# A change to a kernel

A Trainium2 kernel in raw Bass. Each change is traced through the code before it is run; then its result is given, and at the end why.

## The inputs

From the reference program:

~~~python
D_MODEL = 1024
BATCH = 1
SEQ = 512
DEPTH = 2
DEC_BATCH = 8
DEC_SEQ = 8
PAST_LEN = 2048
PAGE_SIZE = 128
N_A = DEPTH // 2
N_B = DEPTH - N_A
CONV_WIDTH = 31
D_FF = 4 * D_MODEL
PLE_DIM = 256
N_HEADS = 8
QK_NOPE = 128
QK_ROPE = 64
V_HEAD = 128
KV_LORA = 512
Q_LORA = 768
ROPE_THETA = 10000.0
Q_BLOCK = 128
EPS = 1e-6
SM_SCALE = (QK_NOPE + QK_ROPE) ** -0.5
kernel_name = 'yoco_conformer_mla_decoder_step'
_drawn_inputs = setup_inputs
def setup_inputs(seed: int = 0) -> dict:
    key = jax.random.key(seed)
    ks = iter(jax.random.split(key, 48))
    def nrm(shape, scale):
        return jax.random.normal(next(ks), shape, jnp.float32) * scale
    def gain(shape):
        return 1.0 + nrm(shape, 0.05)
    n_pages = PAST_LEN // PAGE_SIZE
    n_used = DEC_BATCH * n_pages
    n_phys = n_used + n_used // 4
    page_table = jax.random.permutation(next(ks), n_phys)[:n_used].reshape(DEC_BATCH, n_pages).astype(jnp.int32)
    return {
        'x_prompt': nrm((BATCH, SEQ, D_MODEL), 1.0),
        'x_sample': nrm((DEC_BATCH, DEC_SEQ, D_MODEL), 1.0),
        'state_conv': nrm((N_A, DEC_BATCH, CONV_WIDTH - 1, D_MODEL), 1.0),
        'cache_kv_latent': nrm((n_phys, PAGE_SIZE, KV_LORA), 1.0),
        'cache_k_rope': nrm((n_phys, PAGE_SIZE, QK_ROPE), 1.0),
        'page_table': page_table,
        'p_prompt': nrm((DEPTH, BATCH, SEQ, PLE_DIM), 1.0),
        'p_sample': nrm((DEPTH, DEC_BATCH, DEC_SEQ, PLE_DIM), 1.0),
        'norm_mix_pre': gain((DEPTH, D_MODEL)),
        'norm_mix_post': gain((DEPTH, D_MODEL)),
        'norm_ff_pre': gain((DEPTH, D_MODEL)),
        'norm_ff_post': gain((DEPTH, D_MODEL)),
        'conv_pw1': nrm((N_A, D_MODEL, 2 * D_MODEL), D_MODEL ** -0.5),
        'conv_dw': nrm((N_A, CONV_WIDTH, D_MODEL), CONV_WIDTH ** -0.5),
        'conv_dw_bias': nrm((N_A, D_MODEL), 0.01),
        'conv_ln_g': gain((N_A, D_MODEL)),
        'conv_ln_b': nrm((N_A, D_MODEL), 0.01),
        'conv_pw2': nrm((N_A, D_MODEL, D_MODEL), D_MODEL ** -0.5),
        'kv_in_norm': gain((D_MODEL,)),
        'w_dkv': nrm((D_MODEL, KV_LORA + QK_ROPE), D_MODEL ** -0.5),
        'kv_norm': gain((KV_LORA,)),
        'w_uk': nrm((KV_LORA, N_HEADS, QK_NOPE), KV_LORA ** -0.5),
        'w_uv': nrm((KV_LORA, N_HEADS, V_HEAD), KV_LORA ** -0.5),
        'w_dq': nrm((N_B, D_MODEL, Q_LORA), D_MODEL ** -0.5),
        'q_norm': gain((N_B, Q_LORA)),
        'w_uq': nrm((N_B, Q_LORA, N_HEADS * (QK_NOPE + QK_ROPE)), Q_LORA ** -0.5),
        'w_o': nrm((N_B, N_HEADS * V_HEAD, D_MODEL), (N_HEADS * V_HEAD) ** -0.5),
        'w_up': nrm((DEPTH, D_MODEL, D_FF), D_MODEL ** -0.5),
        'w_down': nrm((DEPTH, D_FF, D_MODEL), D_FF ** -0.5),
        'ple_proj': nrm((DEPTH, PLE_DIM, D_MODEL), PLE_DIM ** -0.5),
        'ple_gate': nrm((DEPTH, D_MODEL, D_MODEL), D_MODEL ** -0.5),
    }
def setup_inputs(seed=0):
    import zlib
    import numpy as np
    out = dict(_drawn_inputs(seed))
    spreads = {}
    factors = {'conv_dw_bias': 2.947, 'conv_ln_b': 6.042}
    for name, (base, spread) in spreads.items():
        noise = np.random.default_rng([zlib.crc32(name.encode()), seed]).standard_normal(out[name].shape)
        drawn = base * np.exp(spread * noise) if base else spread * noise
        out[name] = __import__('jax').numpy.asarray(drawn.astype(out[name].dtype))
    for name, factor in factors.items():
        out[name] = (out[name] * factor).astype(out[name].dtype)
    return out
~~~

## The kernel

This version passes the check below. Parts that the changes do not touch are left out, as marked.

~~~python
from contextlib import ExitStack
import numpy as np
import concourse.bass as bass
from concourse import mybir
F32 = mybir.dt.float32
F32R = mybir.dt.float32r
I32 = mybir.dt.int32
ACT = mybir.ActivationFunctionType
ALU = mybir.AluOpType
AX = mybir.AxisListType
P = 128
D = 1024
# ... lines 13 to 16 left out
NS, TQ = 8, 8
# ... lines 18 to 28 left out
NCH = FF // P // FC
PLE = 256
NH, DN, DR, DV = 8, 128, 64, 128
CL, QL = 512, 768
PAGES, PAGE = 16, 128
EPS = 1e-6
SCALE = (DN + DR) ** -0.5
NEG = -1e30
RING, WRING = 4, 4
SLOT = 4 * (CL + DR)
# ... lines 39 to 41 left out
VW = VP + NS * VSQ
class Order:
    def __init__(self, keys):
        self.at = {k: n + 1 for n, k in enumerate(keys)}
    def __call__(self, *key):
        return self.at[key]
PHASES = [("pw1", 8, KT, 2, 2), ("pw2", 4, KT, 2, 1), ("ffa", 4 * NCH, 0, 0, 1), ("pw2b", 4, KT, 2, 1),
          ("ple0", 1, 2, 8, 1), ("ffb", 4 * NCH, 0, 0, 1), ("gate0", 4, KT, 2, 1), ("dkv", 3, KT, 2, (1, 1, 2)), ("dq", 3, KT, 2, 1),
          ("uq", 6, QL // P, 2, (2, 2, 2, 2, 4, 4)), ("kvh", 4, CL // P, 0, 2), ("cache", 1, 0, 0, 0), ("wo", 2, KT, 2, 1), ("uv", 2, CL // P, 0, 1),
          ("wob", 2, KT, 2, 1),
          ("mlp1", 4 * NCH, 0, 0, 1), ("ple1", 1, 2, 8, 1), ("gate1", 4, KT, 2, 1)]
RAW0, DENSE0, UNIT0, UNITS = {}, {}, {}, {}
PARTS, KIND = [], []
_d = _u = 0
for _n, _s, _k, _t, _parts in PHASES:
    RAW0[_n], DENSE0[_n], UNIT0[_n] = len(PARTS), _d, _u
# ... lines 58 to 81 left out
PART0, PART_AT = [], []
for _d, (_g, _k, _j) in enumerate(DENSE):
    PART0.append(len(PART_AT))
    PART_AT += [(_d, _q) for _q in range(1 if (_k, _j) == ("dkv", 2) else 2)]
PART0.append(len(PART_AT))
# ... lines 87 to 101 left out
def used_by():
    last = {}
    for p, tiles in TILES.items():
        for n, (_, j, t) in enumerate(tiles):
            d = DENSE0[p] + j
            last[d, t * (PART0[d + 1] - PART0[d]) // slab_tiles(p, j)] = UNIT0[p] + n + 1
    for p in ("ffa", "ffb"):
        for at, (kind, c, n) in enumerate(FF_UNITS):
            s, q = divmod(n, 2) if kind == "U" else (n // 4, n % 4 // 2)
            last[DENSE0[p] + FF_SLABS.index((kind, c, s)), q] = UNIT0[p] + at + 1
    for c in range(NCH):
        for n in range(8):
            last[DENSE0["mlp1"] + 4 * c + n % 4 // 2, n % 2] = UNIT0["mlp1"] + 24 * c + n + 1
        for n in range(16):
            last[DENSE0["mlp1"] + 4 * c + 2 + n % 8 // 4, n % 4 // 2] = UNIT0["mlp1"] + 24 * c + 8 + n + 1
# ... lines 117 to 119 left out
STATS = [("x0", KT), ("lv", KT), ("y0", KT), ("x1", KT), ("m0", KT), ("x2", KT), ("ck", CL // P), ("cq", QL // P),
# ... lines 121 to 154 left out
GAINS = [("mix_pre0", KT), ("mix_pre1", KT), ("mix_post0", KT), ("mix_post1", KT), ("ff_pre0", KT), ("ff_pre1", KT),
         ("ff_post0", KT), ("ff_post1", KT), ("dw_bias", KT), ("ln_g", KT), ("ln_b", KT), ("kv_in", KT),
         ("kv_norm", CL // P), ("q_norm", QL // P)]
# ... lines 158 to 177 left out
def decoder_step(nc, io):
    with ExitStack() as ctx:
        def sb(name, shape, dt=F32):
            return ctx.enter_context(nc.sbuf_tensor(name, shape, dt))
        def sem(name):
            return ctx.enter_context(nc.semaphore(name))
        PS = ctx.enter_context(nc.psum_tensor("bank", [P, 8, 512], F32))
        bank = [PS[:, i, :] for i in range(8)]
        X = sb("X", [P, KT, T])
        AH, AL = sb("AH", [P, KT, T], F32R), sb("AL", [P, KT, T], F32R)
# ... lines 188 to 191 left out
        BH, BL = sb("BH", [P, FC, T], F32R), sb("BL", [P, FC, T], F32R)
        Y = sb("Y", [P, KT, T])
        with nc.sbuf_tensor("HELD", [P, RING * SLOT + 2 * WRING * WPART], F32) as HELD:
            pass
        RAW = sb("RAW", [P, RING, SLOT])
        WH, WL = sb("WH", [P, WRING, WPART], F32R), sb("WL", [P, WRING, WPART], F32R)
        R1 = sb("R1", [P, 2, H])
        with nc.sbuf_tensor("LATENTS", [P, 4 * TP], F32) as LATENTS:
            pass
        R2 = sb("R2", [P, 2, H])
        acc, sq = sb("acc", [P, 2, H]), sb("sq", [P, 2, H])
        scaled, prod = sb("scaled", [P, 2, H]), sb("prod", [P, 2, H])
        root = sb("root", [P, 2, H])
        ident, ones = sb("ident", [P, P]), sb("ones", [P, P])
        gains = sb("gains", [P, NG])
        taps = sb("taps", [P, KT, CW])
        eps = sb("eps", [P, 1])
        tiny = sb("tiny", [P, 8])
        with nc.sbuf_tensor("MORE", [P, 5 * PLE + 4 * WPART], F32R) as MORE:
            pass
        S = sb("S", [P, 8064])
# ... lines 213 to 227 left out
        QLAT = S[:, 2880:4928].rearrange("p (s c q) -> p s c q", s=NS, c=4)
# ... lines 229 to 236 left out
        LATS = LATENTS[:, :].rearrange("p (c h s t) -> p c h s t", c=4, h=NH, s=NS)
# ... lines 238 to 249 left out
        hi_done, lo_done, pe_read_raw = sem("hi_done"), sem("lo_done"), sem("pe_read_raw")
        unit_done, bank_free = sem("unit_done"), sem("bank_free")
        consts, ones_set, vecs, x_in = sem("consts"), sem("ones_set"), sem("vecs"), sem("x_in")
# ... lines 253 to 259 left out
        SG = NS // 2 * (CW - 1)
# ... lines 261 to 305 left out
            return 4 * h + m
        read_before = {"sw": "pw1", "kv": "gate0", "mx": "dkv", "cq": "dq", "ff1": "wob"}
        gain_of = {"x0": "mix_pre0", "ff0": "ff_pre0", "g0": None, "kv": "kv_in", "mx": "mix_pre1",
                   "cq": None, "ff1": "ff_pre1", "g1": None, "sw": None}
        tokens = [(b * P, P) for b in range(4)] + [(TP, TS)]
        SLABS = {n: s for n, s, *_ in PHASES}
        KR_STEP = 7
        SM = Order([("mask",), ("new_top",)] + [(w, j) for j in range(2) for w in ("top", "bias")] + [("sum", j) for j in range(2)])
        NSM = len(SM.at)
        UNITS2 = 2 * NS
        CHUNKS = 3
        OUTS = 3
        MERGES = 5
        Q4_PARTS = 18
        UNIT_PAGES = 8 * CL
        ROPES = [HELD[:, 4 * UNIT_PAGES:4 * UNIT_PAGES + 8 * DR], HELD[:, 4 * UNIT_PAGES + 8 * DR:4 * UNIT_PAGES + 16 * DR],
                 S[:, 2304:2816], S[:, 6720:7232]]
        def half_pages(u, s):
            a = (u + 1) % 4 * UNIT_PAGES + s * 4 * CL
            return HELD[:, a:a + 4 * CL]
        def unit_ropes(u):
            return ROPES[u % 4]
        kvt_done, kvt_used, key_halves = sem("kvt_done"), sem("kvt_used"), sem("key_halves")
        v_mm, v_used, uk_mm, uk_used, ql_mm, ql_used = (sem("v_mm"), sem("v_used"), sem("uk_mm"), sem("uk_used"),
                                                        sem("ql_mm"), sem("ql_used"))
        s_mm, s_masked, s_max, s_exp, s_rec, p_ready = (sem("s_mm"), sem("s_masked"), sem("s_max"), sem("s_exp"),
# ... lines 332 to 342 stand in the diff
            sem("new_mm"), sem("csn_set"), sem("sm_step"), sem("exp_done"), sem("spt_mm"),
            sem("spt_c"), sem("out_mm"), sem("lat_out"))
        out_done = sem("out_done")
        dve_step, dup_set, zeroed = sem("dve_step"), sem("dup_set"), sem("zeroed")
# ... lines 347 to 411 stand in the diff
                return RAW[:, g % RING, a:b]
            def free(g, i=0):
                kind, j = KIND[g - RING]
                if kind == "cache":
                    sp.wait_ge(unit_read, UNITS2)
                    return
                if kind == "uv":
                    sp.wait_ge(uv_mm, 4 * j + 4)
                    return
                if kind == "kvh":
                    sp.wait_ge(pe_read_raw, j + 1)
                sp.wait_ge(lo_done, PART0[DENSE0[kind] + j + 1])
            def dense(phase, w, kt, n, first=0):
                for j in range(SLABS[phase]):
                    g = RAW0[phase] + j
                    free(g)
                    sp.dma_start(slot(g, 0, kt * n).rearrange("p (k n) -> p k n", k=kt),
                                 w.rearrange("(k p) n -> p k n", p=P)[:, :, (first + j) * n:(first + j + 1) * n])\
                        .then_inc(landed[g % RING], 16)
            def mlp(layer, phase):
                up = io["w_up"][layer].rearrange("(k p) (c n) -> p c k n", p=P, n=256)
                down = io["w_down"][layer].rearrange("(c k p) n -> p c k n", p=P, k=FC)
                g0, d0 = RAW0[phase], DENSE0[phase]
                with sp.Fori(0, NCH) as i:
                    for j in range(RING):
                        g = g0 + j
                        dst = slot(g, 0, WSLOT)
                        sp.wait_ge(lo_done, PART0[d0 + j - RING + 1] + 2 * RING * i)
                        sp.wait_ge(ones_set, 1)
                        if j < 2:
                            sp.dma_start(dst.rearrange("p (c k n) -> p c k n", c=1, k=KT),
                                         up[:, bass.ds(2 * i + j, 1)]).then_inc(landed[g % RING], 16)
                        else:
                            n = (j - 2) * 512
                            sp.dma_start(dst.rearrange("p (c k n) -> p c k n", c=1, k=FC),
                                         down[:, bass.ds(i, 1), :, n:n + 512]).then_inc(landed[g % RING], 16)
# ... lines 448 to 501 left out
            for j in range(3):
# ... lines 503 to 508 left out
                else:
                    for c in range(2):
                        sp.dma_start(slot(g, 0, KT * P).rearrange("p (k n) -> p k n", k=KT)[:, :, 64 * c:64 * c + 64],
                                     wk[:, :, CL:CL + DR]).then_inc(landed[g % RING], 16)
# ... lines 513 to 516 left out
            for j in range(6):
# ... lines 518 to 520 left out
                heads, e0, e1 = ((2 * j, 2 * j + 1), 0, DN) if j < 4 else (range(4 * (j - 4), 4 * (j - 4) + 4), DN, DN + DR)
# ... lines 522 to 524 left out
            for j in range(4):
                g = RAW0["kvh"] + j
# ... lines 527 to 535 left out
            sp.wait_ge(unit_read, UNITS2 - 2)
            dense("wo", io["w_o"][0], KT, 256)
            sp.wait_ge(unit_read, UNITS2)
# ... lines 539 to 589 left out
        def part_width(d):
            kt, n = slab_shape(*DENSE[d][1:])
            return kt, n // (PART0[d + 1] - PART0[d])
        def raw_part(d, q):
            g, kind, j = DENSE[d]
            if kind == "kvh":
# ... lines 596 to 599 left out
        spare = PART0[DENSE0["mlp1"]]
# ... lines 601 to 612 left out
        def split_part(t, d, q):
            room = part_room(t, PART0[d] + q)
            if DENSE[d][1] == "kvh":
# ... lines 616 to 618 left out
        def prev(order, key, back):
            n = order.at[key] - back
            return next((k for k, v in order.at.items() if v == n), None)
        def used_at(d, q):
            _, kind, j = DENSE[d]
            if kind == "kvh":
                return (v_mm, j + 1) if q else (kvt_done, 2 * j + 2)
            return unit_done, USED_BY[d, q]
        @block.scalar
        def _(act):
            def hi_part(w):
# ... lines 630 to 635 left out
                if DENSE[d][1] == "wo":
                    act.wait_ge(unit_read, UNITS2 - 1)
                nc.scalar.activation(split_part(WH, d, q), raw_part(d, q), ACT.Copy).then_inc(hi_done, 1)
            def hi(d):
                for w in range(PART0[d], PART0[d + 1]):
                    hi_part(w)
            part = [PART0[DENSE0["pw2"] + 2]]
# ... lines 643 to 651 left out
            def root_of(st, h):
# ... lines 653 to 663 left out
                before = [k for k in ROOT.at if k[1] == h and ROOT(*k) < ROOT(st, h)]
# ... lines 665 to 701 left out
            act.wait_ge(ones_set, 3)
# ... lines 703 to 745 left out
            def gather_state(m):
# ... lines 747 to 750 left out
                nc.scalar.activation(state_in[:, m % 2, :].rearrange("p (s j) -> p s j", s=NS),
                                     V[:, m, VP:VW].rearrange("p (s c) -> p s c", s=NS)[:, :, TQ:VSQ], ACT.Copy)\
# ... lines 753 to 767 left out
            def history(r):
                act.wait_ge(history_turned, r + 1)
                for i in range(2):
                    nc.scalar.activation(V[:, 2 * r + i, VP:VW].rearrange("p (s c) -> p s c", s=NS)[:, :, 0:CW - 1],
                                         bank[5][:, 2 * SG * i:2 * SG * i + 2 * SG].rearrange("p (s c) -> p s c", s=NS),
# ... lines 773 to 1078 left out
            def kv_output(j):
# ... lines 1080 to 1083 left out
                nc.scalar.activation(kv_stage[0:n, 0:CL], bank[4][0:n, 0:CL], ACT.Copy).then_inc(kv_staged, 1)
                nc.scalar.activation(kv_stage[0:n, CL:CL + DR], bank[5][0:n, 0:DR], ACT.Copy).then_inc(kv_staged, 1)
                act.wait_ge(kv_staged, 2 * j + 2)
                for a, b, prompt, sample in ((0, CL, "new_kv_prompt", "new_kv_sample"),
                                             (CL, CL + DR, "new_kr_prompt", "new_kr_sample")):
# ... lines 1089 to 1099 left out
            def head_keys(hd):
                act.wait_ge(kvt_done, hd + 1)
                if hd:
                    act.wait_ge(s_mm, 4 * hd)
# ... lines 1104 to 1112 left out
            def pt(hd, qb):
                n = 4 * hd + qb
                act.wait_ge(pt_mm, n + 1)
                if qb == 0 and hd:
                    act.wait_ge(pv_mm, hd)
# ... lines 1118 to 1123 left out
            def head_out(hd):
                act.wait_ge(pv_mm, hd + 1)
# ... lines 1126 to 1149 left out
            def weights(u):
                i, j = divmod(u, 2)
# ... lines 1152 to 1161 left out
            def turned_weights(u):
                act.wait_ge(spt_mm, u + 1)
                if u:
                    act.wait_ge(unit_read, u)
# ... lines 1166 to 1170 left out
            nc.scalar.activation(CSN[0:64], bank[2][0:64, 0:CL], ACT.Copy).then_inc(csn_set, 1)
            for i in range(NS):
# ... lines 1173 to 1179 left out
            weigh(NS - 1)
# ... lines 1181 to 1188 left out
            def output(n):
                act.wait_ge(y_turned, n + 1)
                if PIECES[n][0] == 4:
                    act.wait_ge(lo_done, PART0[DENSE0["gate1"] + 1])
# ... lines 1193 to 1208 left out
        def _(pool):
            def lo_part(w):
                d, q = PART_AT[w]
                pool.wait_ge(hi_done, w + 1)
                if DENSE[d][1] == "wo":
                    pool.wait_ge(unit_read, UNITS2 - 1)
# ... lines 1215 to 1220 left out
                nc.gpsimd.tensor_tensor(dst, src, hi, ALU.subtract).then_inc(lo_done, 1)
            def lo(d):
                for w in range(PART0[d], PART0[d + 1]):
                    lo_part(w)
            part = [PART0[DENSE0["pw2"] + 2]]
# ... lines 1226 to 1240 left out
            nc.gpsimd.memset(ones[:], 1.0 / D).then_inc(ones_set, 1)
            nc.gpsimd.memset(eps[:], EPS).then_inc(ones_set, 1)
            nc.gpsimd.memset(V[:, :, 0:CW - 1], 0.0).then_inc(ones_set, 1)
# ... lines 1244 to 1247 left out
            pool.wait_ge(lo_done, 2)
            lo(1)
            def gated_rows(m, h):
                pool.wait_ge(gate_sig, 2 * m + h + 1)
                if h == 0:
                    nc.gpsimd.tensor_tensor(V[:, m, CW - 1:CW - 1 + H], scaled[:, 0, :], prod[:, 0, :], ALU.mult)\
                        .then_inc(v_done, 1)
                    return
                nc.gpsimd.tensor_tensor(V[:, m, CW - 1 + H:VP], scaled[:, 1, 0:TP - H], prod[:, 1, 0:TP - H],
                                        ALU.mult).then_inc(v_done, 1)
                nc.gpsimd.tensor_tensor(
                    V[:, m, VP:VW].rearrange("p (s c) -> p s c", s=NS)[:, :, CW - 1:VSQ],
                    scaled[:, 1, TP - H:H].rearrange("p (s c) -> p s c", s=NS),
                    prod[:, 1, TP - H:H].rearrange("p (s c) -> p s c", s=NS), ALU.mult).then_inc(v_done, 1)
# ... lines 1262 to 1264 left out
            for m in range(KT):
# ... lines 1266 to 1272 left out
                if m < KT - 1:
                    gated_rows(m + 1, 0)
                    lo_part(PART0[m + 3])
                    gated_rows(m + 1, 1)
                    lo_part(PART0[m + 3] + 1)
# ... lines 1278 to 1393 left out
            lo_next(3)
            for h, m in tiles_of("ck"):
                add("ck", h, m)
            lo_next(4)
            for h in range(2):
                for m in range(2):
                    add("cq", h, m)
            for m in range(2, 6):
                add("cq", 0, m)
            lo_next()
            add("cq", 1, 2)
            lo_next()
            for m in range(3, 6):
                add("cq", 1, m)
            lo_next(2)
            pool.wait_ge(ck_val, 8)
            nc.gpsimd.tensor_copy(CS[:, :, :], CK[:, :, TP:T]).then_inc(cs_done, 1)
            pool.wait_ge(cs_done, 1)
            nc.gpsimd.memset(KRZ[0][DR:P], 0.0).then_inc(key_halves, 1)
            pool.wait_ge(key_halves, 1)
            rest = part[0] + 20
            lo_next(PART0[DENSE0["kvh"]] + 2 - part[0])
            pool.wait_ge(lo_done, part[0])
            pool.wait_ge(rope_step, 4)
            nc.gpsimd.tensor_copy(KRZ[0][0:DR], KR[0:DR, 0:TP]).then_inc(key_halves, 1)
            pool.wait_ge(kv_turned, 5)
# ... lines 1420 to 1425 stand in the diff
                dst = Q4[1 if i else 0]
                for d in range(4):
                    for m in range(4):
                        a = (m + d) % 4
                        nc.gpsimd.tensor_copy(dst[32 * a:32 * a + 32, 4 * m:4 * m + 4], QLAT[32 * m:32 * m + 32, i])\
                            .then_inc(q4_staged, 1)
# ... lines 1432 to 1445 stand in the diff
                nc.gpsimd.tensor_copy(QS[:, 0:4, :], QLAT[:, i]).then_inc(qs_set, 1)
                for r in range(2):
                    nc.gpsimd.tensor_copy(QS[:, 4 + r, :], QRS[r][:, 64 * i:64 * i + 64]).then_inc(qs_set, 1)
                pool.wait_ge(q4_staged, Q4_PARTS * (i + 1))
# ... lines 1450 to 1455 stand in the diff
            for _ in range(3):
                pool.sem_inc(qs_set, 1)
            lo_next(rest - part[0])
            after_mixer("y1")
            mlp(1)
        @block.vector
        def _(dve):
            steps = [0]
            def link(ins):
                steps[0] += 1
                ins.then_inc(dve_step, 1)
                dve.wait_ge(dve_step, steps[0])
            def lo(v, h, m, src):
                dve.wait_ge(a_hi, A(v, h, m))
                g = gain_of[v]
                if g:
                    nc.vector.scalar_tensor_tensor(out=half(AL, m, h), in0=src, scalar=gain(g, m),
                                                   in1=half(AH, m, h).bitcast(F32), op0=ALU.mult, op1=ALU.subtract)\
                        .then_inc(a_lo, 1)
                else:
                    nc.vector.tensor_tensor(half(AL, m, h), src, half(AH, m, h).bitcast(F32), ALU.subtract)\
                        .then_inc(a_lo, 1)
            def row(st, h):
                dve.wait_ge(sum_done, SUM(st, h))
                f = R1[:, h, :]
                if st in ("m0", "m1"):
                    link(nc.vector.tensor_tensor(acc[:, h, :], f, f, ALU.mult))
                    f = acc[:, h, :]
                link(nc.vector.tensor_tensor(R2[:, h, :], f, f, ALU.mult))
                nc.vector.tensor_tensor(root[:, h, :], bank[4 + h][:, 0:H], R2[:, h, :], ALU.mult).then_inc(row_step, 1)
            def rstd(st, h):
                dve.wait_ge(root_done, ROOT(st, h))
                if st in SCALED_BY_INPUT:
                    link(nc.vector.reciprocal(root[:, h, :], root[:, h, :]))
                    f = acc[:, h, :] if st in ("m0", "m1") else R1[:, h, :]
                    nc.vector.tensor_tensor(rstd_row(st, h), root[:, h, :], f, ALU.mult).then_inc(rstd_done, 1)
# ... lines 1492 to 1494 left out
            def update(st, h, post, v, first=0, last=KT + 1):
                def scaled_by_rstd(m):
                    if m >= 2:
                        dve.wait_ge(x_done, XU(st, h, m - 2))
                    nc.vector.scalar_tensor_tensor(out=scaled_tile_of(st, h, m), in0=half(Y, m, h), scalar=gain(post, m),
                                                   in1=rstd_row(st, h), op0=ALU.mult, op1=ALU.mult).then_inc(y_scaled, 1)
# ... lines 1501 to 1521 left out
            def weight_lo(w):
                d, q = PART_AT[w]
                dve.wait_ge(hi_done, w + 1)
                nc.vector.tensor_tensor(split_part(WL, d, q), raw_part(d, q), split_part(WH, d, q).bitcast(F32),
                                        ALU.subtract).then_inc(lo_done, 1)
            def scaled_rows(m, h):
                for t, buf in enumerate((scaled, prod)):
# ... lines 1529 to 1532 left out
                    nc.vector.tensor_tensor(buf[:, h, :], bank[n][:, 0:H], R1[:, h, :], ALU.mult).then_inc(bank_free, 1)
            def convolve(m, first, last):
# ... lines 1535 to 1538 left out
                for c in range(first, last):
                    dst, src, w = chain[c % 2], V[:, m, c:c + H], taps[:, m, c:c + 1]
                    if c == 0:
                        nc.vector.tensor_scalar(dst, src, w, gain("dw_bias", m), ALU.mult, ALU.add).then_inc(conv_step, 1)
                    elif c == 1:
                        nc.vector.tensor_scalar(dst, src, w, None, ALU.mult).then_inc(conv_step, 1)
                    else:
                        dve.wait_ge(conv_step, c - 1 + CWV * m)
                        nc.vector.scalar_tensor_tensor(out=dst, in0=src, scalar=w, in1=dst, op0=ALU.mult, op1=ALU.add)\
# ... lines 1548 to 1562 left out
            late = [0]
            def conv_late_taps(n):
                if late[0] == 0:
                    dve.wait_ge(history_copied, KT)
                for x in range(late[0], min(late[0] + n, KT * CW)):
                    m, c = divmod(x, CW)
                    w = taps[:, m, c:c + 1]
                    for part in range(2):
                        if part == 0:
                            run, src, out = bank[6][:, 0:TP - H], V[:, m, H + c:TP + c], Y[:, m, H:TP]
                        else:
                            run = bank[6][:, TP - H:H].rearrange("p (s t) -> p s t", s=NS)
                            src = V[:, m, VP:VW].rearrange("p (s c) -> p s c", s=NS)[:, :, c:c + TQ]
                            out = Y[:, m, TP:T].rearrange("p (s t) -> p s t", s=NS)
                        if 2 * x + part >= 2:
                            dve.wait_ge(conv_late, 2 * x + part - 1)
                        if c == 0:
                            nc.vector.tensor_scalar(run, src, w, gain("dw_bias", m), ALU.mult, ALU.add)\
                                .then_inc(conv_late, 1)
                        else:
                            nc.vector.scalar_tensor_tensor(out=run if c < CW - 1 else out, in0=src, scalar=w, in1=run,
                                                           op0=ALU.mult, op1=ALU.add).then_inc(conv_late, 1)
                late[0] += n
# ... lines 1586 to 1623 left out
            def scaled_tile(h, m):
# ... lines 1625 to 1627 left out
                nc.vector.tensor_tensor(z_slot(h, m), half(Y, m, h), rstd_row("lv", h), ALU.mult)\
# ... lines 1629 to 1644 left out
            def u_square(phase, c, n):
                at = (0 if phase == "ffa" else 4 * NCH) + 4 * c + n + 1
                ring = R1 if phase == "ffa" else RS
                dve.wait_ge(relu_done, at)
                dve.wait_ge(u_lo, at)
                nc.vector.tensor_tensor(prod[:, n % 2, :], ring[:, n % 2, :],
                                        bank[(UNIT0[phase] + FF_AT["U", c, n]) % BANKS][:, 0:H], ALU.mult)\
# ... lines 1652 to 1753 left out
            def mlp(layer):
                post, v, sty, stx, st = (f"mix_post{layer}", f"ff{layer}", f"y{layer}", f"x{2 * layer + 1}", f"m{layer}")
                u0, b0 = UNIT0[f"mlp{layer}"], UP * NCH * layer
                def u_square(c, n):
                    dve.wait_ge(relu_done, b0 + n + 1 + UP * c)
                    dve.wait_ge(u_lo, b0 + n + 1 + UP * c)
                    nc.vector.tensor_tensor(prod[:, n % 2, :], R1[:, n % 2, :], bank[(u0 + n) % BANKS][:, 0:H],
                                            ALU.mult).then_inc(bank_free, 1)
# ... lines 1762 to 1825 left out
            def gate(layer, first, last):
                for n, (h, m) in list(enumerate(GATE_ORDER))[first:last]:
                    dve.wait_ge(sig_done, 16 * layer + n + 1)
                    nc.vector.tensor_tensor(R1[:, n % 2, :], prod[:, n % 2, :], half(E, m, h), ALU.mult)\
# ... lines 1830 to 1862 left out
            link(nc.vector.tensor_tensor(KR, KR, r1, ALU.mult))
# ... lines 1864 to 1871 left out
            def ck_value(h):
                dve.wait_ge(rstd_done, RSTD("ck", h))
                for m in range(4):
                    nc.vector.scalar_tensor_tensor(out=half(CK, m, h), in0=half(CK, m, h), scalar=gain("kv_norm", m),
                                                   in1=rstd_row("ck", h), op0=ALU.mult, op1=ALU.mult).then_inc(ck_val, 1)
# ... lines 1877 to 1881 left out
            def cq_value(h, m):
                if h or m > 1:
                    dve.wait_ge(a_lo, A("cq", *((h, m - 2) if m > 1 else (0, m + 4))))
                nc.vector.scalar_tensor_tensor(out=bank[6 + m % 2][:, 0:H], in0=half(Y, m, h), scalar=gain("q_norm", m),
                                               in1=rstd_row("cq", h), op0=ALU.mult, op1=ALU.mult).then_inc(cq_scaled, 1)
# ... lines 1887 to 1909 left out
            def rotate(n, t):
                dve.wait_ge(rot_done, n + 1)
                for b, c0, c1 in ((6, 0, TP), (7, TP, T)):
                    nc.vector.tensor_tensor(flat["prod"][:, c0:c1], bank[b][:, 0:c1 - c0], SIN[:, c0:c1], ALU.mult)\
                        .then_inc(rope_step, 1)
                nc.vector.tensor_tensor(t, t, COS, ALU.mult).then_inc(rope_step, 1)
# ... lines 1916 to 1934 left out
            def head_values(hd):
                dve.wait_ge(v_mm, hd // 2 + 1)
                if hd:
                    dve.wait_ge(pv_mm, hd)
# ... lines 1939 to 1942 left out
            def head_uk(hd):
# ... lines 1944 to 1946 left out
                nc.vector.tensor_copy(ukT, bank[3][:, 0:CL]).then_inc(uk_used, 1)
            def head_latent(hd):
                dve.wait_ge(ql_mm, hd + 1)
                nc.vector.tensor_copy(QLAT.rearrange("p s c (h t) -> p c s h t", h=NH)[:, :, :, hd, :],
                                      bank[3][:, 0:256].rearrange("p (c s t) -> p c s t", c=4, s=NS))\
                    .then_inc(ql_used, 1)
            def top(hd, qb):
                n, c = 4 * hd + qb, 4 * (qb % 2)
                b = bank[4 + n % 2]
                dve.wait_ge(s_mm, n + 1)
                nc.vector.tensor_tensor(b[:, qb * P:(qb + 1) * P], b[:, qb * P:(qb + 1) * P], cmask, ALU.add)\
                    .then_inc(s_masked, 1)
                dve.wait_ge(s_masked, n + 1)
                nc.vector.tensor_reduce(tiny[:, c:c + 1], b[:, 0:(qb + 1) * P], AX.X, ALU.max).then_inc(s_max, 1)
                dve.wait_ge(s_max, 2 * n + 1)
                nc.vector.tensor_scalar(tiny[:, c + 1:c + 2], tiny[:, c:c + 1], -SCALE, None, ALU.mult)\
                    .then_inc(s_max, 1)
            def norm(hd, qb):
                n, c = 4 * hd + qb, 4 * (qb % 2)
                dve.wait_ge(s_exp, n + 1)
                nc.vector.reciprocal(tiny[:, c + 3:c + 4], tiny[:, c + 2:c + 3]).then_inc(s_rec, 1)
                dve.wait_ge(s_rec, n + 1)
                w = (qb + 1) * P
                nc.vector.tensor_scalar(PB[n % 2][:, 0:w], PB[n % 2][:, 0:w], tiny[:, c + 3:c + 4], None,
                                        ALU.mult).then_inc(p_ready, 1)
            def head_out(hd):
                dve.wait_ge(a_hi, A("o", 0, hd))
                nc.vector.tensor_tensor(AL[:, hd, 0:TP], out_bank(hd)[:, 0:TP], AH[:, hd, 0:TP].bitcast(F32), ALU.subtract)\
                    .then_inc(a_lo, 1)
            def sample_ropes():
                for r in range(2):
                    dve.wait_ge(qrs_mm, r + 1)
                    nc.vector.tensor_copy(QRS[r].rearrange("p (s h t) -> p h s t", s=NS, h=NH),
# ... lines 1980 to 1985 stand in the diff
                    dup = DUP[e].rearrange("p (r a c) -> p a r c", r=2, a=4)
                    for a in range(4):
                        nc.vector.tensor_copy(dup[:, a], ident[:, DR * e:DR * e + DR].rearrange("p (r c) -> p r c", r=2))\
                            .then_inc(dup_set, 1)
                nc.vector.memset(KZ, 0.0).then_inc(zeroed, 1)
                nc.vector.memset(NMASK, NEG).then_inc(zeroed, 1)
                dve.wait_ge(zeroed, 2)
                for r in range(2):
                    rows = slice(32 * r, 32 * r + 32)
                    nc.vector.tensor_copy(KZ[rows, r, :], KR[rows, TP:T]).then_inc(dup_set, 1)
                nc.vector.tensor_copy(NMASK[:, 56:64], nmask).then_inc(dup_set, 1)
            def turn_pages(u, s):
                dve.wait_ge(*half_landed(u, s))
                if u >= 2:
                    dve.wait_ge(score_mm, u - 1)
                nc.vector.transpose(TURN[u % 2][:, 0:16, 128 * s:128 * s + 128].rearrange("p b (k j) -> p k b j", k=4),
                                    half_pages(u, s).rearrange("p (k b j) -> p k b j", k=4, b=16)).then_inc(keys_turned, 1)
            def turn_ropes(u):
                dve.wait_ge(*ropes_landed(u))
                nc.vector.transpose(TURN[u % 2][:, 16:18, 0:256].rearrange("p b (k j) -> p k b j", k=8),
                                    unit_ropes(u).rearrange("p (k b j) -> p k b j", k=8, b=2)).then_inc(keys_turned, 1)
            def step(ins):
                ins.then_inc(sm_step, 1)
            def new_top(i):
                dve.wait_ge(new_mm, 1 + i)
                step(nc.vector.tensor_tensor(SN, NEW_SCORES, NMASK[:, 56 - TQ * i:120 - TQ * i], ALU.add))
# ... lines 2012 to 2018 left out
            def unit_top(u):
                i, j = divmod(u, 2)
                dve.wait_ge(score_mm, u + 1)
                step(nc.vector.tensor_reduce(col(TOP, j), all_scores(u), AX.XY, ALU.max))
                dve.wait_ge(sm_step, SM("top", j) + NSM * i)
                if j == 0:
                    step(nc.vector.tensor_scalar(nm(0), col(TOP, 0), col(TOP, 4), -SCALE, ALU.max, ALU.mult))
                else:
                    step(nc.vector.tensor_scalar(nm(j), col(TOP, j), -SCALE, nm(j - 1), ALU.mult, ALU.min))
            def unit_sum(u):
                i, j = divmod(u, 2)
# ... lines 2030 to 2032 left out
                else:
                    dve.wait_ge(sm_step, SM("sum", 0) + NSM * i)
                    step(nc.vector.tensor_scalar(total_of(j), total_of(j - 1), col(ALPHA, j), col(PSUMS, j),
                                                 ALU.mult, ALU.add))
            def gain_output(u):
                i, j = divmod(u, 2)
                dve.wait_ge(unit_read, u + 1)
                if j == 0:
                    nc.vector.tensor_copy(OUT, value_bank(u)[:, :]).then_inc(out_done, 1)
                else:
                    dve.wait_ge(out_done, 1 + OUTS * (i + 1))
                    nc.vector.scalar_tensor_tensor(out=OUT, in0=OUT, scalar=col(ALPHA, j), in1=value_bank(u)[:, :],
                                                   op0=ALU.mult, op1=ALU.add).then_inc(out_done, 1)
            def finish(i):
# ... lines 2047 to 2055 left out
                step(nc.vector.tensor_scalar(col(MERGE, 1), col(BOTH, 3), col(FACTOR, 1), None, ALU.mult))
                dve.wait_ge(merge_step, 3 + MERGES * i)
                step(nc.vector.tensor_scalar(col(MERGE, 2), col(BOTH, 1), col(FACTOR, 0), col(MERGE, 1),
                                             ALU.mult, ALU.add))
# ... lines 2060 to 2062 left out
                nc.vector.tensor_scalar(JOIN, TWICE, col(FACTOR, 0), col(MERGE, 3), ALU.mult, ALU.mult)\
# ... lines 2064 to 2080 left out
            dve.wait_ge(kvt_done, NH)
# ... lines 2082 to 2112 left out
            for i in range(NS):
                u, more = 2 * i, i < NS - 1
# ... lines 2115 to 2133 left out
            keep(NS - 1)
# ... lines 2135 to 2152 left out
        def _(pe):
# ... lines 2154 to 2158 left out
            def wpart(d, k, t):
                w = part_width(d)[1]
                q, c = divmod(t * P, w)
                a = k * w + c
                return tuple(part_room(t, PART0[d] + q)[:, a:a + P] for t in (WH, WL))
            def rows(src, k, h):
                return half(src[0], k, h), half(src[1], k, h)
            def ready(d, t, i=None):
                w = PART0[d] + t * P // part_width(d)[1] + 1
                pe.wait_ge(lo_done, w if i is None else w + 2 * RING * i)
# ... lines 2169 to 2184 left out
            def product(phase, v, first=0, last=None, src=None):
                kt = part_width(DENSE0[phase])[0]
                for n, (h, j, t) in list(enumerate(TILES[phase]))[first:last]:
                    u, d = UNIT0[phase] + n, DENSE0[phase] + j
# ... lines 2189 to 2213 left out
            def product_by_rows(phase, v, units):
                h = TILES[phase][0][0]
                for k in range(KT):
                    pe.wait_ge(a_lo, A(v, h, k))
                    for n in range(units):
                        _, j, t = TILES[phase][n]
                        u, d = UNIT0[phase] + n, DENSE0[phase] + j
# ... lines 2221 to 2243 left out
            def pw1_units(m, h, first=0, last=2):
                for t in range(first, last):
                    pe.wait_ge(lo_done, 2 * m + t + 1)
# ... lines 2247 to 2280 left out
            pe.wait_ge(ones_set, 3)
# ... lines 2282 to 2336 left out
            def ff_up(phase, c, first=0, last=4):
                h = int(phase == "ffb")
                for n in range(first, last):
                    u, d = UNIT0[phase] + FF_AT["U", c, n], DENSE0[phase] + FF_SLABS.index(("U", c, n // 2))
# ... lines 2341 to 2347 left out
            def ff_up_by_rows(phase, units):
                h = int(phase == "ffb")
                for k in range(KT):
                    pe.wait_ge(a_lo, A("ff0", h, k))
                    for n in range(units):
                        u, d = UNIT0[phase] + FF_AT["U", 0, n], DENSE0[phase] + FF_SLABS.index(("U", 0, n // 2))
# ... lines 2354 to 2359 left out
            def ff_down(phase, c, first=0, last=8):
                h, b0 = int(phase == "ffb"), 4 * NCH * int(phase == "ffb")
                for n in range(first, last):
                    u, d = UNIT0[phase] + FF_AT["D", c, n], DENSE0[phase] + FF_SLABS.index(("D", c, n // 4))
# ... lines 2364 to 2417 left out
            def mlp(layer):
                phase, sty, stx, st = f"mlp{layer}", f"y{layer}", f"x{2 * layer + 1}", f"m{layer}"
                d0, u0, b0 = DENSE0[phase], UNIT0[phase], UP * NCH * layer
# ... lines 2421 to 2508 left out
            def turn_kv(j):
# ... lines 2510 to 2517 left out
                nc.tensor.transpose(bank[5][0:n, 0:DR], KR[0:DR, t0:t0 + n], ident[0:DR, 0:DR])\
# ... lines 2519 to 2531 left out
            def head_slab(hd):
                d = DENSE0["kvh"] + hd // 2
                return d, PART0[d] % WRING, RAW[:, (RAW0["kvh"] + hd // 2) % RING]
            def head_keys(hd):
                d, w, _ = head_slab(hd)
                pe.wait_ge(lo_done, PART0[d] + 1)
# ... lines 2538 to 2543 left out
                ins.then_inc(kvt_done, 1)
            def pair_values(hd, q):
                d, w, _ = head_slab(hd)
                w = (w + 1) % WRING
                pe.wait_ge(lo_done, PART0[d] + 2)
# ... lines 2549 to 2556 left out
                if q == 1:
                    ins.then_inc(v_mm, 1)
# ... lines 2559 to 2566 left out
            def head_latent(hd):
                pe.wait_ge(uk_used, hd + 1)
                if hd % 2:
                    pe.sem_inc(pe_read_raw, 1)
# ... lines 2571 to 2574 left out
            def head_scores(hd, qb):
# ... lines 2576 to 2586 left out
                nc.tensor.matmul(dst, QR[:, hd // 2, q], KRZ[hd % 2][:, 0:w], start=False, stop=True)\
                    .then_inc(s_mm, 1)
# ... lines 2589 to 2597 left out
            def head_out(hd):
# ... lines 2599 to 2605 left out
                ins.then_inc(pv_mm, 1)
# ... lines 2607 to 2620 left out
            def scores(j):
# ... lines 2622 to 2628 left out
                ins.then_inc(score_mm, 1)
# ... lines 2630 to 2635 left out
            def values(u):
# ... lines 2637 to 2640 left out
                for k in range(4):
                    for g in range(2):
                        ins = nc.tensor.matmul(dst[g], SPT[:, k * P + 64 * g:k * P + 64 * g + 64],
                                               half_pages(u, g)[:, k * CL:(k + 1) * CL],
                                               start=k == 0 and (j > 0 or g == 1), stop=k == 3)
                ins.then_inc(unit_read, 1)
# ... lines 2647 to 2656 left out
            def sequence(i, e):
                pe.wait_ge(q4_set, i + 1)
                pe.wait_ge(out_done, OUTS * i + 1)
                pe.wait_ge(lat_out, i + 1)
                pe.wait_ge(keys_turned, 2 * CHUNKS * i + CHUNKS)
# ... lines 2662 to 2666 left out
                pe.wait_ge(keys_turned, 2 * CHUNKS * i + 2 * CHUNKS)
# ... lines 2668 to 2678 left out
                pe.wait_ge(qs_set, 3 * i + 3)
                new_keys([QS[:, c, :] for c in range(6)])
                pe.wait_ge(spt_c, 3 * i + 3)
                pe.sem_inc(seen, 1)
# ... lines 2683 to 2733 left out
            with pe.Fori(0, NS // 2) as o:
                with pe.Fori(0, 2) as e:
                    sequence(2 * o + e, e)
            pe.wait_ge(swap_read, NS)
            product("wo", None, 0, 1)
            pe.wait_ge(out_done, OUTS * (NS + 1))
            pe.wait_ge(lat_out, NS + 1)
            give()
            product("wo", None, 1, 2)
            pe.wait_ge(lat_out, NS + 2)
# ... lines 2744 to 2787 left out
_INS = ["x_prompt", "x_sample", "state_conv", "cache_kv_latent", "cache_k_rope", "page_table", "p_prompt", "p_sample",
# ... lines 2789 to 2791 left out
_OUTS = [("y_prompt", (1, TP, D)), ("y_sample", (NS, TQ, D)), ("new_conv_prompt", (1, 1, CW - 1, D)),
         ("new_conv_sample", (1, NS, CW - 1, D)), ("new_kv_prompt", (1, TP, CL)), ("new_kr_prompt", (1, TP, DR)),
         ("new_kv_sample", (NS, TQ, CL)), ("new_kr_sample", (NS, TQ, DR))]
def shape_constants():
# ... lines 2796 to 2800 left out
    hd = DR // 2
    freqs = (np.float32(1.0) / np.float32(10000.0) ** (np.arange(hd, dtype=np.float32) / np.float32(hd)))
    pos = np.concatenate([np.arange(TP), np.tile(PAGES * PAGE + np.arange(TQ), NS)]).astype(np.float32)
# ... lines 2804 to 2806 left out
    for g in range(2):
        for r in range(hd):
            c[g * DR + hd + r, 1472 + g * DR + r] = -1.0
            c[g * DR + r, 1472 + g * DR + hd + r] = 1.0
    return c
def kernel(**inputs):
# ... lines 2813 to 2815 left out
    arrays, io = {}, {}
    for name in _INS:
        a = np.ascontiguousarray(inputs[name])
        arrays[f"in_{name}"] = a
        io[name] = nc.dram_tensor(f"in_{name}", a.shape, mybir.dt.from_np(a.dtype), kind="ExternalInput").ap()
    arrays["in_consts"] = shape_constants()
    io["consts"] = nc.dram_tensor("in_consts", (P, 1600), F32, kind="ExternalInput").ap()
    for name, shape in _OUTS:
        io[name] = nc.dram_tensor(f"out_{name}", shape, F32, kind="ExternalOutput").ap()
# ... lines 2825 to 2827 left out
~~~

## The check

Each version is built for the chip and then run in the instruction-level simulator with its race detector on. The run must end, and the outputs must be finite and agree with the reference within bounds. A version can fail by a data race, a semaphore race, a deadlock, NaN or inf, wrong values, a read of memory that it has not written, or a refusal by the build. The simulator fills memory that was never written with NaN and refuses most reads of bytes that still belong to an earlier tile.

## Change 1, to the kernel above

~~~diff
--- before.py
+++ after.py
@@ -332,11 +332,11 @@
                                                         sem("s_rec"), sem("p_ready"))
         pt_mm, pt_used, pv_mm = sem("pt_mm"), sem("pt_used"), sem("pv_mm")
         table_in, keys_turned, score_mm, unit_read, q4_staged, csn_mm = (
-            [sem(f"table_in{e}") for e in range(2)], sem("keys_turned"), sem("score_mm"), sem("unit_read"), sem("q4_staged"),
+            sem("table_in"), sem("keys_turned"), sem("score_mm"), sem("unit_read"), sem("q4_staged"),
             sem("csn_mm"))
         ropes_in = [sem(f"ropes_in{k}") for k in range(4)]
         pages_in = [[sem(f"pages_in{k}{h}") for h in range(2)] for k in range(4)]
-        q4_set, qs_set, seen = sem("q4_set"), sem("qs_set"), sem("seen")
+        q4_set, qs_set, seen, rows_set = sem("q4_set"), sem("qs_set"), sem("seen"), sem("rows_set")
         swap_mm, swap_read, merge_step, merge_exp, fixed = (sem("swap_mm"), sem("swap_read"), sem("merge_step"),
                                                             sem("merge_exp"), sem("fixed"))
         new_mm, csn_set, sm_step, exp_done, spt_mm, spt_c, out_mm, lat_out = (
@@ -347,65 +347,16 @@
         uv_natural, uv_turned = sem("uv_natural"), sem("uv_turned")
         qrs_mm, qrs_c, uv_mm, y_turned, y_copied_v, y_copied_a = (sem("qrs_mm"), sem("qrs_c"), sem("uv_mm"),
                                                                   sem("y_turned"), sem("y_copied_v"), sem("y_copied_a"))
-        table = sb("table", [1, 2 * PAGES], I32)
+        table, rows_of, row_in_page = (sb(n, [P, NS], I32) for n in ("table", "rows_of", "row_in_page"))
         block = ctx.enter_context(nc.Block())
         def half_landed(u, s):
-            return pages_in[u % 4][s], 64 * (u // 4 + 1)
+            return pages_in[u % 4][s], 16 * (u // 4 + 1)
         def ropes_landed(u):
-            return ropes_in[u % 4], 128 * (u // 4 + 1)
+            return ropes_in[u % 4], 16 * (u // 4 + 1)
         def cache_loads(sp):
-            def load_table(i):
-                sp.dma_start(table[0:1, i % 2 * PAGES:(i % 2 + 1) * PAGES], io["page_table"][i:i + 1, :])                    .then_inc(table_in[i % 2], 16)
-            def pages_of(u):
-                i = u // 2
-                if u % 2 == 0:
-                    sp.wait_ge(table_in[i % 2], 16 * (i // 2 + 1))
-                    sp.wait_ge(ones_set, 1)
-                at = u % 4 * 8
-                pages = [sp.value_load(table[0:1, at + n:at + n + 1], min_val=0,
-                                       max_val=io["cache_kv_latent"].shape[0] - 1) for n in range(8)]
-                if u % 2 and i + 2 < NS:
-                    load_table(i + 2)
-                return pages
-            def load_latents(u, pages):
-                for n in range(8):
-                    dst = half_pages(u, n // 4).rearrange("p (a c) -> p a c", a=1)[:, :, n % 4 * CL:(n % 4 + 1) * CL]
-                    sp.dma_start(dst, io["cache_kv_latent"].rearrange("n p c -> p n c")[:, bass.ds(pages[n], 1)])\
-                        .then_inc(half_landed(u, n // 4)[0], 16)
-            def load_ropes(u, pages):
-                for n in range(8):
-                    dst = unit_ropes(u).rearrange("p (a c) -> p a c", a=1)[:, :, n * DR:(n + 1) * DR]
-                    sp.dma_start(dst, io["cache_k_rope"].rearrange("n p c -> p n c")[:, bass.ds(pages[n], 1)])\
-                        .then_inc(ropes_landed(u)[0], 16)
-            load_table(0)
-            load_table(1)
-            sp.wait_ge(ones_set, 1)
-            sp.wait_ge(lo_done, PART0[DENSE0["kvh"] + 4])
-            sp.wait_ge(pe_read_raw, 3)
-            pages = pages_of(0)
-            load_latents(0, pages)
-            sp.wait_ge(kvt_done, NH)
-            sp.wait_ge(v_mm, NH // 2)
-            load_ropes(0, pages)
-            pages = pages_of(1)
-            load_latents(1, pages)
-            load_ropes(1, pages)
-            pages = pages_of(2)
-            load_latents(2, pages)
-            late = pages_of(3)
-            sp.wait_ge(ones_set, 1)
-            sp.wait_ge(pe_read_raw, 4)
-            load_latents(3, late)
-            sp.wait_ge(s_mm, 4 * NH)
-            load_ropes(2, pages)
-            sp.wait_ge(pv_mm, NH)
-            load_ropes(3, late)
-            for u in range(4, UNITS2):
-                pages = pages_of(u)
-                sp.wait_ge(ones_set, 1)
-                sp.wait_ge(unit_read, u - 3)
-                load_latents(u, pages)
-                load_ropes(u, pages)
+            for n in range(PAGES):
+                sp.dma_start(table[8 * n:8 * n + 8, :], io["page_table"].rearrange("s (n o) -> n o s", o=1)[n]
+                             .broadcast_to((8, NS)), allow_slow_non_contiguous=True).then_inc(table_in, 16)
         @block.sync
         def _(sp):
             def slot(g, a, b):
@@ -1420,6 +1371,7 @@
             pool.wait_ge(key_halves, 2)
             nc.gpsimd.memset(KRZ[1][0:DR], 0.0).then_inc(key_halves, 1)
             pool.wait_ge(key_halves, 3)
+            nc.gpsimd.iota(row_in_page[:, :], [[0, NS]], base=0, channel_multiplier=1).then_inc(rows_set, 1)
             before = PART0[DENSE0["wo"]]
             lo_next(before - part[0])
             def stage_queries(i):
@@ -1432,14 +1384,41 @@
                     pool.wait_ge(q4_staged, Q4_PARTS * i + 4 * d + 4)
                 for r in range(2):
                     nc.gpsimd.tensor_copy(dst[:, 16 + r], QRS[r][:, 64 * i:64 * i + 64]).then_inc(q4_staged, 1)
+            def load_latents(u):
+                i, j = divmod(u, 2)
+                for s in range(2):
+                    nc.gpsimd.indirect_dma_start(
+                        half_pages(u, s), None, io["cache_kv_latent"].rearrange("n (g k) c -> (n g) (k c)", g=8),
+                        bass.IndirectOffsetOnAxis(ap=rows_of[:, i:i + 1], axis=0),
+                        element_offset=(8 * j + 4 * s) * CL).then_inc(half_landed(u, s)[0], 16)
+            def load_ropes(u):
+                i, j = divmod(u, 2)
+                nc.gpsimd.indirect_dma_start(
+                    unit_ropes(u), None, io["cache_k_rope"].rearrange("n (g k) c -> (n g) (k c)", g=8),
+                    bass.IndirectOffsetOnAxis(ap=rows_of[:, i:i + 1], axis=0),
+                    element_offset=8 * j * DR).then_inc(ropes_landed(u)[0], 16)
+            pool.wait_ge(rows_set, 3)
+            pool.wait_ge(lo_done, PART0[DENSE0["kvh"] + 4])
+            pool.wait_ge(pe_read_raw, 3)
+            load_latents(0)
+            pool.wait_ge(kvt_done, NH)
+            pool.wait_ge(v_mm, NH // 2)
+            load_ropes(0)
+            load_latents(1)
+            load_ropes(1)
+            load_latents(2)
+            pool.wait_ge(pe_read_raw, 4)
+            load_latents(3)
             pool.wait_ge(ql_used, NH)
             pool.wait_ge(qrs_c, 2)
             stage_queries(0)
             pool.wait_ge(q4_staged, Q4_PARTS)
             pool.sem_inc(q4_set, 1)
             pool.wait_ge(s_mm, 4 * NH)
+            load_ropes(2)
             stage_queries(1)
             pool.wait_ge(pv_mm, NH)
+            load_ropes(3)
             for i in range(1, NS):
                 if i > 1:
                     pool.wait_ge(new_mm, i)
@@ -1450,6 +1429,10 @@
                 pool.wait_ge(score_mm, 2 * i)
                 nc.gpsimd.tensor_copy(Q4[0], Q4[1]).then_inc(q4_set, 1)
                 if i < NS - 1:
+                    for u in (2 * i + 2, 2 * i + 3):
+                        pool.wait_ge(unit_read, u - 3)
+                        load_latents(u)
+                        load_ropes(u)
                     pool.wait_ge(q4_set, i + 1)
                     stage_queries(i + 1)
             pool.wait_ge(new_mm, NS)
@@ -1980,6 +1963,12 @@
                                           bank[r][:, 0:512].rearrange("p (h s t) -> p h s t", s=NS, h=NH))\
                         .then_inc(qrs_c, 1)
             def set_constants():
+                dve.wait_ge(rows_set, 1)
+                nc.vector.tensor_scalar(row_in_page[:, :], row_in_page[:, :], 7, None, ALU.bitwise_and).then_inc(rows_set, 1)
+                dve.wait_ge(table_in, 16 * PAGES)
+                dve.wait_ge(rows_set, 2)
+                nc.vector.scalar_tensor_tensor(out=rows_of[:, :], in0=table[:, :], scalar=8.0, in1=row_in_page[:, :],
+                                               op0=ALU.mult, op1=ALU.add).then_inc(rows_set, 1)
                 dve.wait_ge(kv_turned, 5)
                 dve.wait_ge(cs_done, 1)
                 for e in range(2):
~~~

### Trace

1. The hunks, in order.
- `table_in` goes from two semaphores to one; `rows_set` is new.
- `table` becomes `[128, 8]` int32; `rows_of` and `row_in_page` are new, same shape. `half_landed` counts 16 per use instead of 64, `ropes_landed` 16 instead of 128. `cache_loads` on SP keeps only 16 table DMAs.
- Pool: `iota` into `row_in_page`, +1 on `rows_set`.
- Pool: indirect `load_latents` and `load_ropes` into `HELD` and `S`, for units 0 to 3, with waits.
- Pool loop: loads of units `2*i+2` and `2*i+3` behind `unit_read`.
- DVE `set_constants`: forms `row_in_page & 7` and `rows_of`.

2. Space. Three tensors of 32 bytes per partition replace one of 128 bytes. No growth.

3. Table load. DMA n writes `table[8n:8n+8, s] = page_table[s, n]`. n=0 fills partitions 0-7, n=15 fills 120-127, so all 128 are written. 16 DMAs of 16 give 256, and DVE waits `table_in >= 16 * PAGES` = 256. That is the full count, so sharing the semaphore hides no partial landing. The source repeats elements with step 0; the Trainium skill, "DMA: Bandwidth & Descriptors", allows a broadcast source. The view `"s (n o) -> n o s"` at `[n]` is `[1, 8]`, broadcast to `(8, 8)`, which matches the destination.

4. `rows_set` chain. The `iota` gives 1. DVE waits 1, the `bitwise_and` gives 2. DVE waits 2, `scalar_tensor_tensor` gives 3. Pool waits 3 before any gather. Each value has one producer, and each read follows its write. `rows_of[p, s] = 8 * page_table[s, p // 8] + p % 8`. The largest value is 159*8+7 = 1279, exact in fp32 and below the 1280 rows of the view. Both SBUF inputs start at partition 0.

5. Gather addresses. `"n (g k) c -> (n g) (k c)"` with g=8 gives k=16 and rows of 16*512 = 8192 elements. `half_pages(u, s)` holds 4*512 = 2048 per partition. Offsets `(8*j + 4*s) * CL` are 0, 2048, 4096, 6144; the last ends at 8192, inside the row. Ropes: rows of 1024, offsets 0 and 512, length 512. Partition p, slot 4s+k of unit j holds token `16*(p%8) + 8j + 4s + k` of page `p//8`. The ropes at slot 4s+k hold the same token. Per sequence 128 partitions × 16 slots give all 2048 tokens once.

6. Does the new key order change the result? `turn_pages` places slot k of half s at columns `128*s + 32*k`, `turn_ropes` places slot 4s+k at `32*(4s+k)`: the same columns. `values` reads `half_pages(u, g)[:, k*CL:(k+1)*CL]` from the same buffer. Cached keys carry no printed mask, and softmax over them does not depend on order. Values are unchanged up to rounding.

7. Landing counts. One DMA of 16 per (u, s): unit 0 waits 16, unit 4 waits 32, unit 15 waits 64 on `pages_in[3]`. Unit u+4's load is issued after `unit_read >= u+1`, so two loads on one semaphore are never in flight together.

8. Waits removed from SP and their new place. `lo_done >= PART0[kvh+4]`, `pe_read_raw >= 3`, `kvt_done`, `v_mm`, `pe_read_raw >= 4`, `s_mm`, `pv_mm` and `unit_read >= u-3` all reappear on Pool ahead of the same loads. `lo_next(before - part[0])` has already issued the kvh parts, so the `lo_done` wait can be met. The `ones_set` waits guard nothing in these buffers. Does SP now run ahead into live slots? The next SP load waits `unit_read >= UNITS2 - 2` = 14. Unit u uses region `(u+1)%4`: unit 14 region 3, unit 15 region 0. RAW slot g spans 2304 elements from `2304*g`. That wait is unchanged, and Pool's last gathers (units 14, 15) fill regions that were equally live before. The cache loads themselves only start after the kvh slabs in their own regions are consumed.

9. Buffer reuse. Load u overwrites region of unit u-4, whose `values` raises `unit_read` to u-3. The DVE readers `turn_pages(u-4)` and `turn_ropes(u-4)` precede `keys_turned`, which PE waits on before that unit's scores. The same wait guarded this on SP, and the transitive order holds.

10. Deadlock around `rows_set >= 3`? Pool blocks there before `stage_queries(0)`. DVE's `set_constants` needs the `iota` and the table. The `iota` sits after `key_halves >= 3`, whose waits include `kv_turned >= 5`, `rope_step >= 4` and `lo_done`. `set_constants` itself already waited `kv_turned >= 5` and `cs_done`. Through `rows_set`, `set_constants` now also waits on Pool's kvh splits `lo_next(PART0[kvh] + 2 - ...)`, and on `rope_step >= 4`, a DVE count. If `set_constants` is called before those rotations, DVE and Pool wait on each other. Likewise the table DMAs come at the SP position of `cache_loads`, after the kvh loads, whose `free(g)` needs `lo_done` of earlier slabs. The call site of `set_constants` is left out. `turn_kv` reads the rotated `KR` to raise `kv_turned`, so `rope_step >= 4` precedes the old wait. No cycle is shown.

11. Pool waits added ahead of `stage_queries(0)`: `pe_read_raw >= 4` comes from `head_latent(7)`, and Pool already waited `ql_used >= NH` there. `kvt_done` and `v_mm` are earlier still. Nothing in the heads needs `q4_set`.

12. Loop, by hand. i=1: Pool waits `score_mm >= 2`, copies Q4, then waits `unit_read >= 1` and `>= 2`, the values of units 0 and 1 of sequence 0. Do these need later Pool work? Sequence 0 waits `qs_set >= 3`, raised earlier in trip i=1 by three copies; it needs `q4_set >= 1` only. If `values(1)` were delayed into sequence 1, that needs `q4_set >= 2`, already raised, and `keys_turned` for units 2 and 3, already loaded. i=6: loads units 14, 15 after `unit_read >= 11, 12`, units 10 and 11 of sequence 5; `qs_set` is then 18 = 3*5+3. i=7 loads nothing. Units 4 to 15 are all covered. DVE waiting for unit 4 pages before serving unit 1 would have hung in the old order as well, since the load waited `unit_read >= 1`; the additional condition is `score_mm >= 2`, which precedes it closely.

13. Legality. Indirect DMA issues from GpSimd, as required. `bitwise_and` runs on int32 in and out. The int32 multiply-add goes through fp32. Whether the builder accepts int32 operands with scalar 8.0, or 2048-element gather rows, is not printed, and the Trainium skill does not say.

14. Weighing. No fault follows from the printed lines. The riskiest new access is the gather's read of `rows_of`, closed by `pool.wait_ge(rows_set, 3)`; next is region reuse, closed by `pool.wait_ge(unit_read, u - 3)`. The remaining risks are a build refusal and a cycle through the unprinted call site. The version is expected to pass.

Verdict before the run: it passes the check (chance of passing: 66 in 100).

### Result

The version failed with a data race.

~~~text
RaceCondition: Serialization hazard (Pool instruction with Q7 core 2 reading SBUF partitions 32-47 then Pool instruction with Q7 core 0 reading SBUF partitions 32-47): the earlier instruction completes at semaphore $210 >= 16 and engine Pool has only waited for $210 >= 0 when the current instruction issues; two Q7 cores both reading, or both writing, the same 16 SBUF partitions at the same time can corrupt data and hang the Pool engine (seen on trn2 hardware). Make the Pool engine wait for the earlier instruction's completion before it issues the current one.
Earlier instruction:
I-4676 :  PL DMACopy out=[dt.float32@HELD_set+6144:[[17408, 128], [1, 2048]]] in=[dt.float32@in_cache_kv_latent_set:[[8192, 1280], [1, 8192]], dt.int32@rows_of_set:[[8, 128], [1, 1]], R[Pool_last_index_4674]] queue=qPoolDynamic mode=Copy oob_is_err=True cce_op=AluOpType.bypass single_packet=False ant_dge_precooked=False  update:S[pages_in01]+=16
Current instruction:
I-4707 :  PL TensorCopy out=[dt.float32@S_set+258304:[[8064, 32], [1, 256]]] in=[dt.float32@S_set+260928:[[8064, 32], [1, 256]]]  update:S[q4_staged]++1
~~~

## Trying a fix

I-4676 is `load_latents(0)` with `s` = 1: `HELD+6144` is 4096 + 2048, and it raises `pages_in01`. While generating it, Q7 core 2 reads partitions 32-47 of `rows_of`. I-4707 is the copy with `d` = 0, `m` = 1 in `stage_queries(0)`: 260928 = 32*8064 + 2880, so `QLAT[32:64, 0]`, where core 0 serves partitions 32-47. Pool waits `ql_used` and `qrs_c` between them, never $210. The change's gathers on Pool set this off; SP issued the old loads. Pool needs each gather's own completion before any copy that starts above partition 0. The same gap stands before `stage_queries(1)` for ropes 2, and before `stage_queries(i + 1)` for ropes 3 and the loop's gathers. Waiting there leaves every gather in place; the waits after each `d` already cover the reverse order.

~~~diff
--- before.py
+++ after.py
@@ -1412,4 +1412,9 @@
             pool.wait_ge(ql_used, NH)
             pool.wait_ge(qrs_c, 2)
+            for u in range(4):
+                for s in range(2):
+                    pool.wait_ge(*half_landed(u, s))
+            for u in range(2):
+                pool.wait_ge(*ropes_landed(u))
             stage_queries(0)
             pool.wait_ge(q4_staged, Q4_PARTS)
@@ -1417,4 +1422,5 @@
             pool.wait_ge(s_mm, 4 * NH)
             load_ropes(2)
+            pool.wait_ge(*ropes_landed(2))
             stage_queries(1)
             pool.wait_ge(pv_mm, NH)
@@ -1435,4 +1441,8 @@
                         load_ropes(u)
                     pool.wait_ge(q4_set, i + 1)
+                    for u in range(2 * i + 1, 2 * i + 4):
+                        for s in range(2):
+                            pool.wait_ge(*half_landed(u, s))
+                        pool.wait_ge(*ropes_landed(u))
                     stage_queries(i + 1)
             pool.wait_ge(new_mm, NS)
~~~

Every gather now completes on its own semaphore before the next shifted copy: units 0 to 3 and ropes 0, 1 first, then ropes 2, then ropes 3 and units 4 to 15. The counts are those DVE already waits for. Each wait needs only a gather that Pool has already issued, so it cannot close a cycle, and no space is added. The remaining risk is a second hazard, from a Pool instruction in left-out lines or the moved loads, that the first report hid. Chance of passing: 77 in 100.

The patched version passed the check.

The run confirms that Pool waiting for the outstanding gathers removes the race, and the check reports no second fault behind it; the patched version was not run on a chip. The patch cures the fault and keeps the change whole. It gives up the overlap of gathers in flight with the staging copies. The three hunks were not tested apart. From `i` = 2 on, the loop's waits for unit `2 * i + 1` repeat waits already met.

## Why change 1 failed

The rule comes from the message: two Q7 cores must not both read, or both write, the same 16 partitions at once, whichever tensors they touch. The Trainium skill, "GPSIMD Engine Reference", adds that consecutive Pool instructions are no barrier between cores. The copies stand in the passing kernel too. There the cache loads were on SP. The hazard is real on trn2: corrupt data or a hung Pool engine.

The trace in hindsight. No step set the gathers beside their neighbours on Pool. Step 11, "Pool waits added ahead of `stage_queries(0)`", stood at the place but tested only for deadlock. Step 14 called the read of `rows_of` "closed by `pool.wait_ge(rows_set, 3)`". That wait orders the write before the read and says nothing about when the read ends. Step 13 stopped at "Indirect DMA issues from GpSimd, as required".

The unchecked assumption was that a gather conflicts only through the bytes it shares with other instructions. The printed code held the conditions: `rows_of[:, i:i + 1]` starts at partition 0, the copies start at `32 * m`, and the failing version waits on `half_landed` and `ropes_landed` in DVE, never in Pool.

The counts and addresses of steps 3 to 7 hold. Step 14's "No fault follows from the printed lines" is false. So is its closing list, "The remaining risks are a build refusal and a cycle through the unprinted call site": neither occurred, in the failing run or in the patched version's, and the race is missing from it.

To carry over. When an indirect DMA moves onto the Pool queue, list the Pool instructions issued before its completion semaphore is waited on, and those still unwaited when it is issued, and compare their start partitions with that of the index operand. Where they differ and both instructions read, or both write, some of the same partitions, check that Pool itself waits for the earlier of the two to complete (for the DMA, its full count) before it issues the later.
